# A change to a kernel

A Trainium2 kernel in raw Bass. Each change is traced through the code before it is run; then its result is given, and at the end why.

## The inputs

From the reference program:

~~~python
D_MODEL = 1024
BATCH = 1
SEQ = 256
DEPTH = 1
DEC_BATCH = 8
DEC_SEQ = 1
PAST_LEN = 2048
PAGE_SIZE = 128
D_CONV = D_MODEL
CONV_W = 3
D_SSM = D_MODEL
SSM_H = 16
SSM_GROUPS = D_SSM // SSM_H
STATE_N = 64
DT_MIN = 0.001
DT_MAX = 0.1
N_EXPERTS = 64
TOP_K = 8
N_ROUTE_GROUPS = 8
TOPK_GROUPS = 4
D_EXPERT = 256
D_SHARED = 256
ROUTED_SCALE = 2.5
LN_EPS = 1e-5
ALPHA = (2.0 * DEPTH) ** 0.25
BETA = (8.0 * DEPTH) ** -0.25
D_IN = 3 * D_CONV + D_SSM + 2 * D_MODEL
kernel_name = "hybrid_shortconv_s5_moe_decode_step"
F32 = jnp.float32
~~~

The reference program's inputs, by name, type and shape:

~~~text
x_prompt: float32 [1, 256, 1024]
x_sample: float32 [8, 1, 1024]
state_conv: float32 [1, 8, 2, 1024]
state_ssm_re: float32 [1, 8, 64, 64]
state_ssm_im: float32 [1, 8, 64, 64]
w_in: float32 [1, 1024, 6144]
b_in: float32 [1, 6144]
conv_w: float32 [1, 3, 1024]
w_conv_out: float32 [1, 1024, 1024]
a_re: float32 [1, 64, 64]
a_im: float32 [1, 64, 64]
log_dt: float32 [1, 64]
ssm_b_re: float32 [1, 64, 64, 16]
ssm_b_im: float32 [1, 64, 64, 16]
ssm_c_re: float32 [1, 64, 16, 64]
ssm_c_im: float32 [1, 64, 16, 64]
ssm_d: float32 [1, 1024]
w_glu: float32 [1, 1024, 1024]
b_glu: float32 [1, 1024]
w_ssm_out: float32 [1, 1024, 1024]
w_o: float32 [1, 1024, 1024]
ln1_g: float32 [1, 1024]
ln1_b: float32 [1, 1024]
w_router: float32 [1, 1024, 64]
router_bias: float32 [1, 64]
w_gate: float32 [1, 64, 1024, 256]
w_up: float32 [1, 64, 1024, 256]
w_down: float32 [1, 64, 256, 1024]
ws_gate: float32 [1, 1024, 256]
ws_up: float32 [1, 1024, 256]
ws_down: float32 [1, 256, 1024]
ln2_g: float32 [1, 1024]
ln2_b: float32 [1, 1024]
~~~

## The kernel

This version passes the check below. Parts that the changes do not touch are left out, as marked.

~~~python
from contextlib import ExitStack
import numpy as np
import concourse.bass as bass
from concourse import mybir
ALU = mybir.AluOpType
ACT = mybir.ActivationFunctionType
AX = mybir.AxisListType
F32 = mybir.dt.float32
I32 = mybir.dt.int32
BF16 = mybir.dt.bfloat16
P = 128
D = 1024
KC = D // P
LP = 256
NS = 8
T = LP + NS
G, H, N = 64, 16, 64
NT = G * N // P
PB = P // 32
SEG = 64
NSEG = LP // SEG
SS = NS // NSEG
ROW = SEG + SS
HC = KC // 2
E = 64
F = 256
FC = F // P
TOPK, RG, TOPG = 8, 8, 4
# ... lines 29 to 31 left out
ALPHA = 2.0 ** 0.25
TC = 3
US, CG, XC, BG, GA, GB, CONV, GLU, SSM, OUT = (i * KC for i in range(10))
STRIPS = 10 * KC
RING = 4
UNIT = 2
# ... lines 38 to 45 left out
V_LN = V_D + KC
# ... lines 47 to 58 left out
        self.eng, self.sem, self.n = eng, sem, 0
    def did(self, ins):
        ins.then_inc(self.sem, 1)
        self.n += 1
        return self.n
    def settle(self):
        self.eng.wait_ge(self.sem, self.n)
def build(nc, x_t, w_front, vecs, b_sm, c_sm, h0, conv_state, w_router, w_gu, w_dn,
          o_y, o_conv_p, o_conv_s, o_ssm_p, o_ssm_s):
    with ExitStack() as ctx:
        def sb(name, shape, dt=F32):
            return ctx.enter_context(nc.sbuf_tensor(name, shape, dt))
        def sem(name):
            return ctx.enter_context(nc.semaphore(name))
        def carve(flat, *shapes):
            at, out = 0, []
            for shape in shapes:
                n = int(np.prod(shape))
                names = "abcd"[:len(shape)]
                v = flat[:, at:at + n].rearrange(f"p ({' '.join(names)}) -> p {' '.join(names)}", **{m: k for m, k in zip(names, shape)})
                out.append(v)
                at += n
            assert at <= flat.shape[1], (at, flat.shape)
            return out
        SL = 64
        SLOTS = 4
        PAIRS = E // 2
# ... lines 86 to 97 stand in the diff
        rounds = sb("rounds", [P, 2], I32)
        idx = sb("idx", [P, 2], mybir.dt.uint32)
        xT = sb("xT", [P, KC, T])
        us = sb("us", [P, KC, T])
        cgb = sb("cgb", [P, KC, T])
        xcb = sb("xcb", [P, KC, T])
        bgb = sb("bgb", [P, KC, T])
        ring = sb("ring", [P, RING, KC, P])
        low = sb("low", [P, 6 * D])
        high = sb("high", [P, 2 * NT * T + 4096 + 2 * NT * SEG + NT * ROW + 2 * NT * 32 + 2 * NT * NS])
        b_in_sm, bb, bT = carve(low[:], (2, NT, 32), (2, NT, 32), (2, KC, P))
        c_re_neg = low[:, 5 * D:6 * D].rearrange("p (t h) -> p t h", h=32)
        gab, gbb = carve(low[:], (KC, T), (KC, T))
        xt, prod, cosT, sinT, decay, cS, h0s = carve(
# ... lines 112 to 135 stand in the diff
        tok = [P, P, NS]
        x_dram = nc.dram_tensor("x_rows_dram", [T, D], F32, kind="Internal").ap()
        tokid = small[:, 0:TC]
        router_bias = sml[0:E, 23, 0:1]
        psum = ctx.enter_context(nc.psum_tensor("banks", [P, 8, 512], F32))
        Y_BANK = (4, 7)
        s_vec, s_x, s_b, s_c, s_h0, s_cst = (sem(n) for n in ("vec_loaded", "x_loaded", "b_loaded", "c_loaded", "h0_loaded", "cst_loaded"))
        slot_loaded = [sem(f"slot{i}_loaded") for i in range(RING)]
        strips_done = sem("strips_done")
# ... lines 145 to 150 stand in the diff
        angles_ready = sem("angles_ready")
        sines_ready = sem("sines_ready")
        bb_ready = sem("bb_ready")
# ... lines 154 to 171 left out
        ssm_stored = sem("ssm_stored")
# ... lines 173 to 177 left out
        x1_ready = sem("x1_ready")
        logits_ready = sem("logits_ready")
# ... lines 180 to 189 left out
        xrow_ready = sem("xrow_ready")
        rows_stored = sem("rows_stored")
        picks_ready = sem("picks_ready")
        counted = sem("counted")
        lists_ready = sem("lists_ready")
        iotas_ready = sem("iotas_ready")
        gathers_cleared = sem("gathers_cleared")
        shared_gu = sem("shared_gu")
        shared_silu = sem("shared_silu")
        shared_h = sem("shared_h")
        shared_dn = sem("shared_dn")
        shared_used = sem("shared_used")
        gu_in = [sem(f"gu_slot{i}_loaded") for i in range(6)]
        dn_in = [sem(f"dn_slot{i}_loaded") for i in range(6)]
        dve_idx = sem("dve_idx")
        shifted = sem("positions_shifted")
        select_ready = sem("select_ready")
        selected = sem("selected")
        idx_ready = sem("idx_ready")
        gathered = [sem(f"gathered{i}") for i in range(2)]
        turned = sem("turned")
        xg_ready = sem("xg_ready")
        gu_done = sem("gu_done")
        silu_done = sem("silu_done")
        hx_ready = sem("hx_ready")
        dn_done = sem("dn_done")
        gain_ready = sem("gain_ready")
# ... lines 217 to 219 left out
        y_split = sem("y_split")
# ... lines 221 to 224 left out
        sw_ready = sem("sw_ready")
        combined = sem("combined")
        added = sem("added")
# ... lines 228 to 241 left out
        with nc.Block() as block:
# ... lines 243 to 245 left out
            def n_turns(eng):
                eng.wait_ge(lists_ready, 1)
                return eng.value_load(rounds[0:1, 0:1], min_val=TURNS, max_val=MOST)
            @block.sync
            def _(sp):
                sp.dma_start(vec[:], vecs).then_inc(s_vec, 16)
                sp.dma_start(xT[:], x_t).then_inc(s_x, 16)
                sp.dma_start(ring[:, 0], w_front[0]).then_inc(slot_loaded[0], 16)
                sp.dma_start(b_in_sm, b_sm).then_inc(s_b, 16)
                for n in range(1, RING):
                    sp.dma_start(ring[:, n], w_front[n]).then_inc(slot_loaded[n], 16)
# ... lines 257 to 263 stand in the diff
                    if n == CONV + RING:
                        sp.wait_ge(u_ready, 1)
                        sp.dma_start(o_conv_p, cgb[:, :, LP - 2:LP]).then_inc(conv_stored, 16)
                        sp.dma_start(o_conv_s[:, :, 0], cst[:, :, 1]).then_inc(conv_stored, 16)
                        sp.dma_start(o_conv_s[:, :, 1], cgb[:, :, LP:T]).then_inc(conv_stored, 16)
                    if n == GLU + 2:
                        sp.wait_ge(fin_ready, 4)
                        sp.dma_start(o_ssm_p, sml[:, 18:20]).then_inc(ssm_stored, 16)
                        sp.dma_start(o_ssm_s, h0s).then_inc(ssm_stored, 16)
                        sp.wait_ge(y_ready_ssm, KC)
# ... lines 274 to 299 stand in the diff
                        s = 2 * (1 - u) + j
                        sp.dma_start(gu[s], w_gu[bass.ds(experts[j], 1)].rearrange("o p f -> (o p) f")).then_inc(gu_in[s], 16)
                    sp.wait_ge(dn_done, it + 1)
                    for j in range(2):
                        s = 2 * (1 - u) + j
# ... lines 305 to 316 stand in the diff
                sp.wait_ge(conv_stored, 16 * 3)
                sp.wait_ge(ssm_stored, 16 * 2)
                sp.wait_ge(stored, 16 * (KC // 2))
            @block.gpsimd
# ... lines 321 to 326 stand in the diff
                pool.affine_select(out=tri[:], in_=ones[:], pattern=[[1, P]], compare_op=ALU.is_gt,
                                   fill=0.0, base=0, channel_multiplier=-1).then_inc(before_ready, 1)
                pool.wait_ge(s_c, 16)
                pool.tensor_scalar(cS[:, 1], cS[:, 1], -1.0, None, ALU.mult).then_inc(negc_ready, 1)
                for k in range(UNITS):
                    pool.wait_ge(demod_done, k + 1)
                    pool.tensor_tensor(prompt_part(0, k), half_prod(k, 0), half_prod(k, 1), ALU.add)
                    pool.tensor_tensor(prompt_part(1, k), half_prod(k, 2), half_prod(k, 3), ALU.subtract).then_inc(xt_made, 1)
# ... lines 335 to 355 left out
                def gather(u):
                    pool.sem_inc(rows_moved, 1)
                    pool.indirect_dma_start(x_rows[:, u], None, x_dram, bass.IndirectOffsetOnAxis(ap=idx[:, u:u + 1], axis=0),
                                            bounds_check=last_x, oob_is_err=False).then_inc(gathered[u], 16)
                for u in range(2):
                    pool.wait_ge(idx_ready, u + 1)
                    gather(u)
                turns = n_turns(pool)
                def gather_next(it, u):
# ... lines 365 to 376 stand in the diff
                def projected(n, out, func):
                    act.wait_ge(strips_done, n + 1)
                    act.activation(out[:, n % KC], psum[:, 5 + n % 2, 0:T], func,
# ... lines 380 to 383 left out
                for r in range(2):
                    act.activation(bT[:, r].rearrange("p (a c) s -> p a (c s)", a=2), psum[:, 2 * r:2 * r + 2, :], ACT.Copy).then_inc(bt_ready, 1)
# ... lines 386 to 410 left out
                act.activation(sml[0:1, 22, 0:1], ones[0:1, 0:1], ACT.Sigmoid)
                act.wait_ge(bias_out, 1)
                act.activation(router_bias, psum[0:E, 1, 0:1], ACT.Copy).then_inc(bias_ready, 1)
                act.wait_ge(scores_cleared, 1)
                act.wait_ge(bias_ready, 1)
                act.wait_ge(logits_scaled, 1)
                act.activation(scores_t[0:E, 0:T], logits_t[0:E], ACT.Sigmoid, bias=router_bias).then_inc(scores_ready, 1)
                for n in range(KC):
                    act.wait_ge(x1_scaled, n + 1)
# ... lines 420 to 429 stand in the diff
                    act.activation(xg[:, u].rearrange("p (b k) s -> p b (k s)", b=2), psum[:, 2:4], ACT.Copy).then_inc(xg_ready, 1)
                rows_in(0, 1)
                def visit(it, u, first=False, last=False):
                    act.wait_ge(gu_done, it + 1)
                    if not first:
                        act.wait_ge(hx_ready, it)
                    act.activation(sil_sl, psum[:, GU_BANK, 0:F], ACT.Silu).then_inc(silu_done, 1)
                    act.wait_ge(h_turned, it + 1)
                    act.activation(hT_sl.rearrange("p f s -> p (f s)"), psum[:, 7, 0:FC * 2 * SL], ACT.Copy).then_inc(hT_ready, 1)
                    if not last:
                        rows_in(1 - u, it + 2)
                    act.wait_ge(dn_done, it + 1)
                    act.wait_ge(gain_ready, it + 1)
                    act.activation(y_terms[:, 0], psum[:, 4:6].rearrange("p b f -> p (b f)"), ACT.Copy, scale=gain[:, u]).then_inc(first_term, 1)
                    act.wait_ge(rest_ready, it + 1)
                    act.activation(y_terms[:, 1], y_rest, ACT.Copy).then_inc(second_term, 1)
                visit(0, 0, first=True)
# ... lines 447 to 452 stand in the diff
                    act.wait_ge(y_scaled, n + 1)
                    act.activation(x1[:, n], x1[:, n], ACT.Identity, bias=vec[:, V_LN + 3 * KC + n:V_LN + 3 * KC + n + 1]).then_inc(y_ready, 1)
            @block.vector
            def _(dve):
                st = Steps(dve, dve_own)
                def do(ins):
                    st.did(ins)
                    st.settle()
# ... lines 461 to 552 left out
                def turned_back(k):
# ... lines 554 to 557 left out
                    for r in range(2):
# ... lines 559 to 562 left out
                        last = dve.tensor_tensor(half_prod(k, with_sin), x_in, sn, ALU.mult)
# ... lines 564 to 658 left out
                for n in range(GLU, SSM):
                    dve.wait_ge(bank_free[n % 2], n // 2 + 1)
                    dve.tensor_tensor(cgb[:, n % KC], us[:, n % KC], xcb[:, n % KC], ALU.mult).then_inc(glu_ready, 1)
# ... lines 662 to 666 left out
                    dve.tensor_tensor(bgb[:, c_], gbb[:, c_], bgb[:, c_], ALU.add).then_inc(m_ready, 1)
                for n in range(OUT, STRIPS):
                    dve.wait_ge(strips_done, n + 1)
# ... lines 670 to 679 stand in the diff
                    do(dve.reciprocal(mu[:, 1], mu[:, 0]))
                    dve.sem_inc(var_ready, 1)
                    dve.wait_ge(std_ready, nth + 1)
                    do(dve.scalar_tensor_tensor(mu[:, 2], mu[:, 1], -0.5, mu[:, 0], ALU.mult, ALU.mult))
                    do(dve.tensor_tensor(mu[:, 2], mu[:, 2], mu[:, 1], ALU.mult))
                    do(dve.scalar_tensor_tensor(mu[:, 0], mu[:, 2], 1.5, mu[:, 1], ALU.add, ALU.mult))
# ... lines 686 to 699 stand in the diff
                    dve.scalar_tensor_tensor(x1[:, n], r_[:, n], vec[:, V_LN + n:V_LN + n + 1], mu[:, 0], ALU.mult, ALU.mult).then_inc(x1_scaled, 1)
                dve.wait_ge(scores_turned, 1)
                scores_in = psum[:, 5, 0:TC * E].rearrange("p (c e) -> p c e", c=TC)
                rb = vec[:, V_RB:V_RB + E].rearrange("p (o e) -> p o e", o=1).broadcast_to([P, TC, E])
                st.did(dve.tensor_copy(scores, scores_in))
                do(dve.tensor_tensor(biased, scores_in, rb, ALU.add))
                for c in range(TC):
                    for g in range(RG):
# ... lines 708 to 729 left out
                do(dve.tensor_tensor(picked, left, masked, ALU.not_equal))
                st.did(dve.tensor_copy(pk[:, 0:2], picked[:, 0:2]))
                st.did(dve.tensor_copy(pk[0:NS, 2], picked[0:NS, 2]))
                st.settle()
                dve.sem_inc(picks_ready, 1)
                st.did(dve.tensor_scalar(left, pk, -1000.0, 1000.0, ALU.mult, ALU.add))
                do(dve.tensor_tensor(wts, scores, picked, ALU.mult))
# ... lines 737 to 749 stand in the diff
                    dve.tensor_tensor(S[:, u].rearrange("p c (j s) -> p c j s", j=2),
                                      iota.rearrange("p (c j s) -> p c j s", c=1, j=1).broadcast_to([P, TC, 2, SL]),
# ... lines 752 to 767 stand in the diff
                do(dve.tensor_reduce(cm, over, AX.X, ALU.add))
# ... lines 769 to 791 stand in the diff
                    dve.tensor_copy(gain[:, u], meta[:, u, 0:1]).then_inc(gain_ready, 1)
                    if not last:
                        dve.wait_ge(selected, it + 1)
                        dve.wait_ge(shifted, it + 2)
                        select(u, (it + 2) % PAIRS, it + 3)
# ... lines 797 to 808 stand in the diff
                        dve.wait_ge(sw_ready, it + 1)
                        dve.wait_ge(gain_ready, it + 1)
                        indices(u, it * 3 + 6)
                    dve.wait_ge(first_term, it + 1)
                    dve.scalar_tensor_tensor(y_rest, psum[:, 4:6].rearrange("p b f -> p (b f)"), gain[:, u], y_terms[:, 0], ALU.mult, ALU.subtract).then_inc(rest_ready, 1)
                    dve.wait_ge(rest_ready, it + 1)
                    dve.wait_ge(second_term, it + 1)
                    dve.tensor_tensor(y_terms[:, 2], y_rest, y_terms[:, 1], ALU.subtract).then_inc(y_split, 1)
                visit(0, 0)
# ... lines 818 to 828 stand in the diff
                    dve.scalar_tensor_tensor(x1[:, n], acc[:, n], vec[:, V_LN + 2 * KC + n:V_LN + 2 * KC + n + 1], mu[:, 0], ALU.mult, ALU.mult).then_inc(y_scaled, 1)
            @block.tensor
            def _(pe):
                pe.wait_ge(s_x, 16)
                def strip(n, rhs, rhs_ready=None, between=None):
# ... lines 834 to 836 left out
                    for k in range(KC):
                        if rhs_ready is not None:
                            pe.wait_ge(rhs_ready, k + 1)
                        ins = pe.matmul(psum[:, 5 + n % 2, 0:T], ring[:, n % RING, k], rhs[:, k], start=(k == 0), stop=(k == KC - 1))
# ... lines 841 to 844 left out
                def state_inputs(k, r):
# ... lines 846 to 850 left out
                    for j in range(UNIT):
                        i = (UNIT * k + j) % PB
                        rows = slice(32 * i, 32 * i + 32)
                        ins = pe.matmul(psum[:, 2 * r + j, 0:T], bT[rows, r, c, :], us[rows, c, :], start=True, stop=True)
                    ins.then_inc(bx_ready, 1)
                def outputs(c):
# ... lines 857 to 864 left out
                    for r in range(2):
                        for i in range(PB):
                            ins = pe.matmul(y_prompt[32 * i:32 * i + 32], (c_re_neg, cS[:, 1])[r][:, PB * c + i], with_sine(c, i // UNIT, r)[:, :, i % UNIT],
                                            start=False, stop=(r == 1))
                    ins.then_inc(y_ready_ssm, 1)
                for n in range(US, CG):
                    if n == TURN_AT:
                        pe.wait_ge(ident_ready, 1)
                        pe.wait_ge(bb_ready, 1)
                        for r in range(2):
                            for c in range(KC):
                                ins = pe.transpose(psum[:, 2 * r + c // 4, (c % 4) * P:(c % 4) * P + P],
# ... lines 877 to 909 left out
                def sum_squares(nth):
                    for k in range(KC):
                        pe.wait_ge(squared, nth * KC + k + 1)
                        ins = column_sum(k, sq, SQUARE_BANK[nth])
                    ins.then_inc(stat_out, 1)
                pe.wait_ge(router_loaded, 16)
                for k in range(KC):
                    ins = pe.matmul(psum[0:E, 1, 0:1], wr[:, k], vec[:, V_LN + KC + k:V_LN + KC + k + 1], start=(k == 0), stop=(k == KC - 1))
# ... lines 918 to 920 left out
                for k in range(KC):
                    ins = pe.matmul(psum[0:E, 0, 0:T], wr_g[:, k], r_[:, k], start=(k == 0), stop=(k == KC - 1))
                ins.then_inc(logits_ready, 1)
                def turn_scores():
                    pe.wait_ge(scores_ready, 1)
                    for c in range(TC):
                        ins = pe.transpose(psum[:, 5, c * E:c * E + E], scores_t[0:E, c * P:c * P + P], ident[0:E, 0:E])
# ... lines 928 to 953 stand in the diff
                    ins.then_inc(selected, 1)
                def turn(u):
# ... lines 956 to 989 stand in the diff
                        pe.wait_ge(gu_in[slots[j]], loaded[j])
                    for k in range(KC):
                        for j in range(2):
                            ins = pe.matmul(psum[SL * j:SL * j + SL, GU_BANK, :], xg[:, u, k, SL * j:SL * j + SL], gu[slots[j]][:, k],
                                            start=(k == 0), stop=(k == KC - 1))
                    ins.then_inc(gu_done, 1)
                    if before is not None:
                        pe.wait_ge(y_split, it)
                        pe.wait_ge(sw_ready, it)
                        combine(1 - u, before)
                    pe.wait_ge(hx_ready, it + 1)
                    for f in range(FC):
                        ins = pe.transpose(psum[:, 7, f * P:f * P + P], h_sl[:, f * P:f * P + P], ident[:])
                    ins.then_inc(h_turned, 1)
                    if gathers is not None:
                        pe.wait_ge(gathered[1 - u], gathers)
# ... lines 1006 to 1012 stand in the diff
                    if before is not None:
                        pe.wait_ge(added, before + (KC + 1))
                    for h in range(2):
                        for f in range(FC):
                            for j in range(2):
                                ins = pe.matmul(psum[SL * j:SL * j + SL, 4 + h, :], hT_sl[:, f, SL * j:SL * j + SL],
                                                dn[slots[j]][:, f, h * 512:h * 512 + 512], start=(f == 0), stop=(f == FC - 1))
                    ins.then_inc(dn_done, 1)
                visit(0, 0, (4, 5), (16, 16), gathers=16)
# ... lines 1022 to 1041 stand in the diff
                sum_of_layer(KC - 1).then_inc(stat_out, 1)
                sum_squares(1)
def kernel(x_prompt, x_sample, state_conv, state_ssm_re, state_ssm_im,
# ... lines 1045 to 1115 left out
~~~

## The check

Each version is built for the chip and then run in the instruction-level simulator with its race detector on. The run must end, and the outputs must be finite and agree with the reference within bounds. A version can fail by a data race, a semaphore race, a deadlock, NaN or inf, wrong values, a read of memory that it has not written, or a refusal by the build. The simulator fills memory that was never written with NaN and refuses most reads of bytes that still belong to an earlier tile.

## Change 1, to the kernel above

~~~diff
--- before.py
+++ after.py
@@ -86,12 +86,15 @@
         BIG = float(1 << 20)
         GU_BANK = 0
         SUM_BANKS = (1, 4, 5)
-        MEAN_BANK, SQUARE_BANK = (4, 7), (7, 0)
-        SHARED_BANKS = (7, 4, 2, 3)
+        MEAN_BANK, SQUARE_BANK = (4, 7), (7, 2)
+        SHARED_BANKS = (7, 6, 2, 3)
+        LAST_BANKS = (1, 2, 3, 6, 0, 4, 5, 1)
         vec = sb("vec", [P, NV])
         ident = sb("ident", [P, P])
         ones = sb("ones", [P, P])
         tri = sb("tri", [P, P])
+        tri16 = sb("tri16", [P, P], BF16)
+        ones16 = sb("ones16", [P, P], BF16)
         mu = sb("mu", [P, 3, T])
         sml = sb("sml", [P, 24, NT])
         cst = sb("cst", [P, KC, 2, NS])
@@ -112,24 +115,27 @@
             high[:], (2, NSEG, NT, ROW), (2, 4, UNIT * LP), (NT, SEG), (NT, SEG), (NT, ROW), (2, NT, 32), (2, NT, NS))
         x_rows, xg, y_flat = carve(low[:], (2, D), (2, KC, P), (2 * D,))
         y_terms, = carve(y_flat.bitcast(BF16)[:, 0:3 * D], (3, D))
-        hT, sil = carve(y_flat, (FC, T), (FC, T))
-        y_rest, hT_sl, h_sl, sil_sl = carve(cgb[:].rearrange("p k t -> p (k t)"), (D,), (FC, 2 * SL), (F,), (F,))
-        gu_ring, dn_ring, wr, gu_4 = carve(high[:], (SLOTS, KC, 2 * F), (SLOTS, FC, D), (KC, E), (KC, 2 * F))
-        xrow, = carve(gu_4.rearrange("p k f -> p (k f)"), (TC, D))
-        scores, rt, top8, cmp, before, scores_t, logits_t = carve(
-            ring[:].rearrange("p s k m -> p (s k m)"),
-            (TC, E), (5, TC, E), (TC, RG, 8), (TC, RG, RG), (RG, RG), (TC * P,), (T,))
+        hT, sil = carve(x_rows.rearrange("p u d -> p (u d)"), (FC, T), (FC, T))
+        hT_sl, h_sl, sil_sl = carve(mu[:].rearrange("p a t -> p (a t)"), (FC, 2 * SL), (F,), (F,))
+        gu_ring, dn_ring, y_rest, _, gu_4 = carve(high[:], (SLOTS, KC, 2 * F), (SLOTS, FC, D), (D,), (64,), (KC, 2 * F))
+        wr = y_rest[:, 0:KC * E].rearrange("p (k e) -> p k e", k=KC)
+        xrow = [y_flat[:, 0:D], y_flat[:, D:2 * D], y_rest]
+        scores, rt, top8, cmp, before, scores_t = carve(
+            xg.rearrange("p u k s -> p (u k s)"),
+            (TC, E), (5, TC, E), (TC, RG, 8), (TC, RG, RG), (RG, RG), (TC * P,))
         gu_5, = carve(ring[:].rearrange("p s k m -> p (s k m)"), (KC, 2 * F))
         dn_4, = carve(bgb[:].rearrange("p k t -> p (k t)"), (FC, D))
         dn_5, = carve(us[:].rearrange("p k t -> p (k t)"), (FC, D))
         gu = [gu_ring[:, i] for i in range(SLOTS)] + [gu_4, gu_5]
         dn = [dn_ring[:, i] for i in range(SLOTS)] + [dn_4, dn_5]
-        val_flat, pos, s_flat, iota, pk, small, group, token_no, sw_flat = carve(
-            xT[:].rearrange("p k t -> p (k t)"), (TC * E * 3,), (TC, E), (2 * TC * SL,), (SL,), (TC, E), (64,), (3, TC, RG), (T,), (T,))
+        val_flat, pos, s_flat, iota, pk_flat, small, group, token_no, sw_flat = carve(
+            xT[:].rearrange("p k t -> p (k t)"), (TC * E * 3,), (TC, E), (2 * TC * SL,), (SL,), (TC * E,), (64,), (3, TC, RG), (T,), (T,))
         val, = carve(val_flat.bitcast(BF16), (TC, E, 2, 3))
         S, = carve(s_flat.bitcast(BF16), (2, TC, 2 * SL))
         sw, = carve(sw_flat.bitcast(BF16), (2, T))
+        pk, = carve(pk_flat.bitcast(BF16), (TC, E))
         wr_g = y_flat[:, D:D + KC * E].rearrange("p (k e) -> p k e", k=KC)
+        logits_t = y_flat[:, D + KC * E:D + KC * E + T]
         meta, dest, gain = carve(sml[:].rearrange("p a t -> p (a t)"), (2, 2), (2, 1), (2, 1))
         r_, x1, sq = xcb[:], cgb[:], us[:]
         acc = xcb[:]
@@ -145,6 +151,11 @@
         bank_free = [sem(f"bank{i}_free") for i in range(2)]
         ident_ready = sem("ident_ready")
         before_ready = sem("before_ready")
+        tri_ready = sem("tri_ready")
+        acc_ready = sem("acc_ready")
+        weights_ready = sem("weights_ready")
+        weights_out = sem("weights_out")
+        weights_read = sem("weights_read")
         scores_cleared = sem("scores_cleared")
         pool_own = sem("pool_own")
         dve_own = sem("dve_own")
@@ -257,7 +268,7 @@
                 sp.dma_start(h0s, h0).then_inc(s_h0, 16)
                 sp.dma_start(cst[:], conv_state).then_inc(s_cst, 16)
                 sp.dma_start(cS, c_sm).then_inc(s_c, 16)
-                parts = [("gu", E, 3), ("dn", E, 3), ("gu", 2, 0), ("gu", 3, 1), ("dn", 2, 0), ("dn", 3, 1), ("gu", 4, 2), ("dn", 4, 2)]
+                parts = [("gu", 2, 0), ("dn", 2, 0), ("gu", 3, 1), ("dn", 3, 1), ("gu", 0, 4), ("dn", 4, 2), ("gu", 4, 2), ("dn", 5, 3)]
                 for n in range(RING, STRIPS):
                     sp.wait_ge(strips_done, n - RING + 1)
                     sp.dma_start(ring[:, n % RING], w_front[n]).then_inc(slot_loaded[n % RING], 16)
@@ -274,26 +285,27 @@
                         sp.dma_start(wr, w_router).then_inc(router_loaded, 16)
                     if n > GLU + 2 and n % 2 == 0 and parts:
                         kind, e, s = parts.pop(0)
+                        if s == 4:
+                            sp.wait_ge(ssm_stored, 16 * 2)
                         if kind == "gu":
                             sp.dma_start(gu[s], w_gu[e]).then_inc(gu_in[s], 16)
                         else:
                             sp.dma_start(dn[s], w_dn[e]).then_inc(dn_in[s], 16)
                 sp.wait_ge(strips_done, STRIPS)
+                sp.dma_start(gu[5], w_gu[1]).then_inc(gu_in[5], 16)
                 sp.dma_start(dn[4], w_dn[0]).then_inc(dn_in[4], 16)
+                sp.dma_start(gu[3], w_gu[5]).then_inc(gu_in[3], 16)
                 sp.wait_ge(stat_out, 2)
                 sp.dma_start(dn[5], w_dn[1]).then_inc(dn_in[5], 16)
                 for c in range(TC):
                     sp.wait_ge(xrow_ready, c + 1)
-                    sp.dma_start(x_dram[c * P:c * P + tok[c]], xrow[0:tok[c], c]).then_inc(rows_stored, 16)
-                sp.wait_ge(rows_stored, 16 * TC)
-                sp.dma_start(gu[4], w_gu[0]).then_inc(gu_in[4], 16)
-                turns = n_turns(sp)
+                    sp.dma_start(x_dram[c * P:c * P + tok[c]], xrow[c][0:tok[c]]).then_inc(rows_stored, 16)
+                sp.wait_ge(lists_ready, 1)
                 refills = sp.value_load(rounds[0:1, 1:2], min_val=TURNS - 1, max_val=MOST - 1)
-                sp.dma_start(gu[5], w_gu[1]).then_inc(gu_in[5], 16)
-                sp.wait_ge(shared_gu, 2 * FC)
-                sp.dma_start(gu[3], w_gu[5]).then_inc(gu_in[3], 16)
-                sp.wait_ge(shared_dn, KC)
-                sp.dma_start(dn[3], w_dn[5]).then_inc(dn_in[3], 16)
+                sp.wait_ge(gu_done, 1)
+                sp.dma_start(gu[4], w_gu[E]).then_inc(gu_in[4], 16)
+                sp.wait_ge(dn_done, 1)
+                sp.dma_start(dn[4], w_dn[E]).then_inc(dn_in[4], 16)
                 def refill(it, experts):
                     sp.wait_ge(gu_done, it + 1)
                     for j in range(2):
@@ -305,12 +317,10 @@
                         sp.dma_start(dn[s], w_dn[bass.ds(experts[j], 1)].rearrange("o p f -> (o p) f")).then_inc(dn_in[s], 16)
                 u = 1
                 refill(1, [6, 7])
-                all_gathered = sp.snap(turns * 16 + 32)
                 with sp.Fori(0, refills) as q:
                     for u in (0, 1):
                         it = q * 2 + (2 + u)
                         refill(it, [(q * 4 + (8 + 2 * u + j)) % E for j in range(2)])
-                sp.wait_ge(gathered[0], all_gathered)
                 for h in range(KC // 2):
                     sp.wait_ge(y_ready, 2 * h + 2)
                     sp.dma_start(o_y[:, 2 * h:2 * h + 2], x1[:, 2 * h:2 * h + 2]).then_inc(stored, 16)
@@ -321,6 +331,7 @@
             def _(pool):
                 st = Steps(pool, pool_own)
                 st.did(pool.memset(ones[:], 1.0))
+                st.did(pool.memset(ones16[:], 1.0))
                 st.settle()
                 pool.affine_select(out=ident[:], in_=ones[:], pattern=[[-1, P]], compare_op=ALU.is_equal,
                                    fill=0.0, base=0, channel_multiplier=1).then_inc(ident_ready, 1)
@@ -365,12 +376,13 @@
                     pool.wait_ge(idx_ready, it + 3)
                     pool.wait_ge(turned, it + 1)
                     gather(u)
-                gather_next(0, 0)
                 with pool.Fori(0, turns) as q:
-                    for u in (1, 0):
-                        gather_next(q * 2 + (2 - u), u)
+                    for u in range(2):
+                        gather_next(q * 2 + u, u)
             @block.scalar
             def _(act):
+                act.wait_ge(before_ready, 1)
+                act.activation(tri16[:], tri[:], ACT.Copy).then_inc(tri_ready, 1)
                 act.wait_ge(angles_ready, 1)
                 act.activation(sml[:, 8:10], sml[:, 8:10], ACT.Sin).then_inc(sines_ready, 1)
                 act.wait_ge(s_vec, 16)
@@ -420,10 +432,11 @@
                     act.activation(x1[:, n], x1[:, n], ACT.Identity, bias=vec[:, V_LN + KC + n:V_LN + KC + n + 1]).then_inc(x1_ready, 1)
                 for c in range(TC):
                     act.wait_ge(xrow_turned, c + 1)
-                    act.activation(xrow[0:tok[c], c], psum[0:tok[c], 2 * (c % 2):2 * (c % 2) + 2].rearrange("p b f -> p (b f)"), ACT.Copy).then_inc(xrow_ready, 1)
-                act.wait_ge(shared_gu, 2 * FC)
-                for f in range(FC):
-                    act.activation(sil[:, f], psum[:, SHARED_BANKS[f], 0:T], ACT.Silu).then_inc(shared_silu, 1)
+                    act.activation(xrow[c][0:tok[c]], psum[0:tok[c], 2 * (c % 2):2 * (c % 2) + 2].rearrange("p b f -> p (b f)"), ACT.Copy).then_inc(xrow_ready, 1)
+                act.wait_ge(logits_ready, 1)
+                for n in range(KC):
+                    act.wait_ge(x1_ready, n + 1)
+                    act.activation(acc[:, n], x1[:, n], ACT.Copy, scale=ALPHA).then_inc(acc_ready, 1)
                 turns = n_turns(act)
                 def rows_in(u, it):
                     act.wait_ge(turned, it)
@@ -447,6 +460,9 @@
                 with act.Fori(0, turns) as q:
                     for u in (1, 0):
                         visit(q * 2 + (2 - u), u)
+                act.wait_ge(shared_gu, 2 * FC)
+                for f in range(FC):
+                    act.activation(sil[:, f], psum[:, SHARED_BANKS[f], 0:T], ACT.Silu).then_inc(shared_silu, 1)
                 visit(turns * 2 + 1, 1, last=True)
                 squares(1, acc)
                 for n in range(KC):
@@ -670,10 +686,12 @@
                     dve.scalar_tensor_tensor(xcb[:, n % KC], xT[:, n % KC], ALPHA, psum[:, 5 + n % 2, 0:T], ALU.mult, ALU.add).then_inc(bank_free[n % 2], 1)
                 for b in range(2):
                     dve.wait_ge(bank_free[b], STRIPS // 2)
-                def norm(nth, src):
+                def norm(nth, src, meanwhile=None):
                     dve.wait_ge(stat_out, 2 * nth + 1)
                     for n in range(KC):
                         dve.scalar_tensor_tensor(src[:, n], psum[:, MEAN_BANK[nth], 0:T], -1.0 / D, src[:, n], ALU.mult, ALU.add).then_inc(centered, 1)
+                    if meanwhile is not None:
+                        meanwhile()
                     dve.wait_ge(centered, KC * (nth + 1))
                     dve.wait_ge(stat_out, 2 * nth + 2)
                     do(dve.tensor_scalar(mu[:, 0], psum[:, SQUARE_BANK[nth], 0:T], 1.0 / D, EPS, ALU.mult, ALU.add))
@@ -686,14 +704,15 @@
                 biased, masked, left, picked, wts = (rt[:, i] for i in range(5))
                 gs, rank, cnt = (group[:, i] for i in range(3))
                 total, cm, over = small[:, 30:33], small[:, 33:34], small[:, 34:38]
-                dve.memset(scores_t, 0.5).then_inc(scores_cleared, 1)
-                dve.wait_ge(iotas_ready, 2)
-                st.did(dve.memset(pk, 0.0))
-                st.did(dve.tensor_copy(val[:, :, :, 1, 0], tokid[:, 0:1].rearrange("p (c o) -> p c o", o=1).broadcast_to([P, TC, E])))
-                st.did(dve.memset(val[:, :, :, 1, 2], 0.0))
-                for c in range(TC):
-                    st.did(dve.memset(val[:, c, :, 1, 1], float(P * c)))
-                norm(0, r_)
+                def constants():
+                    dve.memset(scores_t, 0.5).then_inc(scores_cleared, 1)
+                    dve.wait_ge(iotas_ready, 2)
+                    st.did(dve.memset(pk, 0.0))
+                    st.did(dve.tensor_copy(val[:, :, :, 1, 0], tokid[:, 0:1].rearrange("p (c o) -> p c o", o=1).broadcast_to([P, TC, E])))
+                    st.did(dve.memset(val[:, :, :, 1, 2], 0.0))
+                    for c in range(TC):
+                        st.did(dve.memset(val[:, c, :, 1, 1], float(P * c)))
+                norm(0, r_, meanwhile=constants)
                 dve.wait_ge(logits_ready, 1)
                 dve.tensor_tensor(logits_t[0:E], psum[0:E, 0, 0:T], mu[0:E, 0], ALU.mult).then_inc(logits_scaled, 1)
                 for n in range(KC):
@@ -737,13 +756,8 @@
                 do(dve.tensor_reduce(total, wts, AX.X, ALU.add))
                 do(dve.reciprocal(total, total))
                 do(dve.tensor_scalar(total, total, ROUTED_SCALE, None, ALU.mult))
-                do(dve.tensor_tensor(wts, wts, total.rearrange("p (c o) -> p c o", o=1).broadcast_to([P, TC, E]), ALU.mult))
-                for term in range(2):
-                    do(dve.tensor_copy(val[:, :, :, 0, term], wts))
-                    do(dve.tensor_tensor(wts, wts, val[:, :, :, 0, term], ALU.subtract))
-                do(dve.tensor_copy(val[:, :, :, 0, 2], wts))
                 dve.wait_ge(counted, 1)
-                st.did(dve.tensor_tensor(pos, psum[:, 6, 0:TC * E].rearrange("p (c e) -> p c e", c=TC), left, ALU.add))
+                do(dve.tensor_tensor(pos, psum[:, 6, 0:TC * E].rearrange("p (c e) -> p c e", c=TC), left, ALU.add))
                 do(dve.tensor_reduce(cm, psum[:, 6, TC * E:TC * E + E], AX.X, ALU.max))
                 def select(u, pair, nth):
                     p2 = pos[:, :, bass.ds(pair * 2, 2)]
@@ -752,16 +766,24 @@
                                       p2.rearrange("p c (j s) -> p c j s", s=1).broadcast_to([P, TC, 2, SL]), ALU.is_equal).then_inc(select_ready, 1)
                     dve.wait_ge(select_ready, nth)
                     dve.tensor_scalar(p2, p2, -float(SL), None, ALU.add).then_inc(shifted, 1)
+                def number(u, base):
+                    dve.wait_ge(dve_idx, base + 2)
+                    dve.tensor_scalar(dest[:, u], meta[:, u, 1:2], 0.0, BIG, ALU.is_equal, ALU.mult).then_inc(dve_idx, 1)
+                    dve.wait_ge(dve_idx, base + 3)
+                    dve.scalar_tensor_tensor(idx[:, u:u + 1], meta[:, u, 1:2], -1.0, dest[:, u], ALU.add, ALU.add).then_inc(idx_ready, 1)
                 def indices(u, base):
                     for j in range(2):
                         h = slice(SL * j, SL * j + SL)
                         dve.tensor_reduce(meta[h, u], psum[h, 6, 6 * j:6 * j + 6].rearrange("p (q v) -> p q v", q=2), AX.X, ALU.add).then_inc(dve_idx, 1)
-                    dve.wait_ge(dve_idx, base + 2)
-                    dve.tensor_scalar(dest[:, u], meta[:, u, 1:2], 0.0, BIG, ALU.is_equal, ALU.mult).then_inc(dve_idx, 1)
-                    dve.wait_ge(dve_idx, base + 3)
-                    dve.scalar_tensor_tensor(idx[:, u:u + 1], meta[:, u, 1:2], -1.0, dest[:, u], ALU.add, ALU.add).then_inc(idx_ready, 1)
+                    number(u, base)
                 for u in range(2):
                     select(u, u, u + 1)
+                for u in range(2):
+                    dve.wait_ge(selected, u + 1)
+                    for j in range(2):
+                        h = slice(SL * j, SL * j + SL)
+                        dve.tensor_reduce(meta[h, u, 1:2], psum[h, 6, 3 * j:3 * j + 3], AX.X, ALU.add).then_inc(dve_idx, 1)
+                    number(u, 3 * u)
                 for i in range(4):
                     st.did(dve.tensor_scalar(over[:, i:i + 1], cm, float(SL * (i + 1)), None, ALU.is_gt))
                 st.settle()
@@ -769,23 +791,25 @@
                 st.did(dve.tensor_scalar(rounds[:, 0:1], cm, float(PER_ROUND), float(TURNS), ALU.mult, ALU.add))
                 do(dve.tensor_scalar(rounds[:, 1:2], cm, float(PER_ROUND), float(TURNS - 1), ALU.mult, ALU.add))
                 dve.sem_inc(lists_ready, 1)
+                do(dve.tensor_tensor(wts, wts, total.rearrange("p (c o) -> p c o", o=1).broadcast_to([P, TC, E]), ALU.mult))
+                for term in range(2):
+                    do(dve.tensor_copy(val[:, :, :, 0, term], wts))
+                    do(dve.tensor_tensor(wts, wts, val[:, :, :, 0, term], ALU.subtract))
+                do(dve.tensor_copy(val[:, :, :, 0, 2], wts))
+                dve.sem_inc(weights_ready, 1)
                 for u in range(2):
-                    dve.wait_ge(selected, u + 1)
-                    indices(u, 3 * u)
-                for f in range(FC):
-                    dve.wait_ge(shared_silu, f + 1)
-                    dve.wait_ge(shared_gu, FC + f + 1)
-                    dve.tensor_tensor(hT[:, f], sil[:, f], psum[:, SHARED_BANKS[FC + f], 0:T], ALU.mult).then_inc(shared_h, 1)
+                    dve.wait_ge(weights_out, u + 1)
+                    for j in range(2):
+                        h = slice(SL * j, SL * j + SL)
+                        dve.tensor_reduce(meta[h, u, 0:1], psum[h, 6, 3 * j:3 * j + 3], AX.X, ALU.add).then_inc(weights_read, 1)
                 turns = n_turns(dve)
-                for n in range(KC):
-                    dve.wait_ge(shared_dn, n + 1)
-                    dve.scalar_tensor_tensor(acc[:, n], x1[:, n], ALPHA, psum[:, 4 + n % 2, 0:T], ALU.mult, ALU.add).then_inc(shared_used, 1)
                 dve.wait_ge(numbers_ready, 1)
-                dve.wait_ge(shared_used, KC)
+                dve.wait_ge(acc_ready, KC)
+                dve.wait_ge(weights_read, 4)
                 dve.sem_inc(added, 1)
-                def add(n, first):
+                def add(n, first, bank):
                     dve.wait_ge(combined, first + (n + 1))
-                    dve.tensor_tensor(acc[:, n], acc[:, n], psum[:, SUM_BANKS[n % 3], 0:T], ALU.add).then_inc(added, 1)
+                    dve.tensor_tensor(acc[:, n], acc[:, n], psum[:, bank, 0:T], ALU.add).then_inc(added, 1)
                 def visit(it, u, before=None, last=False):
                     dve.wait_ge(idx_ready, it + 1)
                     dve.tensor_scalar(sw[:, u], token_no, meta[:, u, 1:2], None, ALU.is_equal).then_inc(sw_ready, 1)
@@ -797,12 +821,12 @@
                     if before is not None:
                         dve.wait_ge(added, before + 1)
                         for n in range(2):
-                            add(n, before)
+                            add(n, before, SUM_BANKS[n % 3])
                     dve.wait_ge(silu_done, it + 1)
                     dve.tensor_tensor(h_sl, sil_sl, psum[:, GU_BANK, F:2 * F], ALU.mult).then_inc(hx_ready, 1)
                     if before is not None:
                         for n in range(2, KC):
-                            add(n, before)
+                            add(n, before, SUM_BANKS[n % 3])
                     if not last:
                         dve.wait_ge(selected, it + 3)
                         dve.wait_ge(turned, it + 1)
@@ -818,11 +842,15 @@
                 with dve.Fori(0, turns) as q:
                     for u in (1, 0):
                         visit(q * 2 + (2 - u), u, before=q * (2 * KC) + KC * (1 - u))
+                for f in range(FC):
+                    dve.wait_ge(shared_silu, f + 1)
+                    dve.wait_ge(shared_gu, FC + f + 1)
+                    dve.tensor_tensor(hT[:, f], sil[:, f], psum[:, SHARED_BANKS[FC + f], 0:T], ALU.mult).then_inc(shared_h, 1)
                 visit(turns * 2 + 1, 1, before=turns * (2 * KC), last=True)
                 last = dve.snap(turns * (2 * KC) + KC)
                 dve.wait_ge(added, last + 1)
                 for n in range(KC):
-                    add(n, last)
+                    add(n, last, LAST_BANKS[n])
                 dve.wait_ge(added, last + (KC + 1))
                 norm(1, acc)
                 for n in range(KC):
@@ -928,26 +956,27 @@
                     ins.then_inc(scores_turned, 1)
                 def shared_in(f):
                     for k in range(KC):
-                        if f == 0:
-                            pe.wait_ge(x1_ready, k + 1)
-                            if k == KC // 2:
-                                turn_scores()
-                        ins = pe.matmul(psum[:, SHARED_BANKS[f], 0:T], gu[3][:, k, f * P:f * P + P], x1[:, k], start=(k == 0), stop=(k == KC - 1))
+                        ins = pe.matmul(psum[:, SHARED_BANKS[f], 0:T], gu[4][:, k, f * P:f * P + P], x1[:, k], start=(k == 0), stop=(k == KC - 1))
                     ins.then_inc(shared_gu, 1)
-                pe.wait_ge(gu_in[3], 16)
-                shared_in(0)
+                turn_scores()
                 for c in range(TC):
                     if c == 2:
                         pe.wait_ge(xrow_ready, 1)
                     for k in range(KC):
+                        if c == 0:
+                            pe.wait_ge(x1_ready, k + 1)
                         ins = pe.transpose(psum[0:tok[c], 2 * (c % 2) + k // 4, (k % 4) * P:(k % 4) * P + P], x1[:, k, c * P:c * P + tok[c]], ident[:])
                     ins.then_inc(xrow_turned, 1)
-                shared_in(1)
+                pe.wait_ge(tri_ready, 1)
                 pe.wait_ge(picks_ready, 1)
                 for c in range(TC + 1):
                     for b in range(min(c + 1, TC)):
-                        ins = pe.matmul(psum[:, 6, c * E:c * E + E], tri[:] if b == c else ones[:], pk[:, b], start=(b == 0), stop=(b == min(c, TC - 1)))
+                        ins = pe.matmul(psum[:, 6, c * E:c * E + E], tri16[:] if b == c else ones16[:], pk[:, b], start=(b == 0), stop=(b == min(c, TC - 1)))
                 ins.then_inc(counted, 1)
+                def select_part(u, q, out):
+                    for c in range(TC):
+                        ins = pe.matmul(psum[:, 6, 0:6], S[:, u, c], val[:, c, u * 2:u * 2 + 2, q], start=(c == 0), stop=(c == TC - 1))
+                    ins.then_inc(out, 1)
                 def select(u, pair):
                     for c in range(TC):
                         ins = pe.matmul(psum[:, 6, 0:12], S[:, u, c], val[:, c, bass.ds(pair * 2, 2)].rearrange("p e q v -> p (e q v)"), start=(c == 0), stop=(c == TC - 1))
@@ -956,34 +985,32 @@
                     for k in range(KC):
                         ins = pe.transpose(psum[:, 2 + k // 4, (k % 4) * P:(k % 4) * P + P], x_rows[:, u, k * P:k * P + P], ident[:])
                     ins.then_inc(turned, 1)
-                pe.wait_ge(xrow_ready, TC)
                 for u in range(2):
-                    shared_in(2 + u)
                     pe.wait_ge(select_ready, u + 1)
                     if u:
                         pe.wait_ge(idx_ready, u)
-                    select(u, u)
-                pe.wait_ge(shared_h, FC)
-                pe.wait_ge(dn_in[3], 16)
-                for n in range(KC):
-                    if n > 1:
-                        pe.wait_ge(shared_used, n - 1)
-                    for f in range(FC):
-                        ins = pe.matmul(psum[:, 4 + n % 2, 0:T], dn[3][:, f, n * P:n * P + P], hT[:, f], start=(f == 0), stop=(f == FC - 1))
-                    ins.then_inc(shared_dn, 1)
-                turns = n_turns(pe)
+                    select_part(u, 1, selected)
+                pe.wait_ge(weights_ready, 1)
+                pe.wait_ge(idx_ready, 2)
+                for u in range(2):
+                    pe.wait_ge(weights_read, 2 * u)
+                    select_part(u, 0, weights_out)
+                pe.wait_ge(xrow_ready, TC)
                 pe.wait_ge(gathered[0], 16)
                 turn(0)
-                pe.wait_ge(shared_used, KC)
-                def combine_chunk(n, u):
+                turns = n_turns(pe)
+                def combine_chunk(n, u, bank, shared=False):
                     for term in range(3):
-                        ins = pe.matmul(psum[:, SUM_BANKS[n % 3], 0:T], y_terms[:, term, n * P:n * P + P], sw[:, u], start=(term == 0), stop=(term == 2))
+                        ins = pe.matmul(psum[:, bank, 0:T], y_terms[:, term, n * P:n * P + P], sw[:, u], start=(term == 0 and not shared), stop=(term == 2))
                     ins.then_inc(combined, 1)
                 def combine(u, first):
                     for n in range(KC):
                         if n > 2:
                             pe.wait_ge(added, first + (n - 1))
-                        combine_chunk(n, u)
+                        combine_chunk(n, u, SUM_BANKS[n % 3])
+                def shared_down(n):
+                    for f in range(FC):
+                        pe.matmul(psum[:, LAST_BANKS[n], 0:T], dn[4][:, f, n * P:n * P + P], hT[:, f], start=(f == 0), stop=False)
                 def visit(it, u, slots, loaded, before=None, gathers=None):
                     pe.wait_ge(xg_ready, it + 1)
                     for j in range(2):
@@ -1006,7 +1033,13 @@
                         turn(1 - u)
                         pe.wait_ge(select_ready, it + 3)
                         pe.wait_ge(idx_ready, it + 2)
+                        pe.wait_ge(weights_read, 4)
                         select(u, (it + 2) % PAIRS)
+                    if gathers is None:
+                        pe.wait_ge(shared_h, FC)
+                        pe.wait_ge(dn_in[4], 32)
+                        shared_down(1)
+                        shared_down(2)
                     for j in range(2):
                         pe.wait_ge(dn_in[slots[j]], loaded[j])
                     pe.wait_ge(hT_ready, it + 1)
@@ -1022,20 +1055,29 @@
                 with pe.Fori(0, turns) as q:
                     n = q * 16 + 16
                     visit(q * 2 + 1, 1, (0, 1), (n, n), before=q * (2 * KC), gathers=q * 16 + 32)
-                    visit(q * 2 + 2, 0, (2, 3), (n, q * 16 + 32), before=q * (2 * KC) + KC, gathers=q * 16 + 32)
-                n = turns * 16 + 16
-                visit(turns * 2 + 1, 1, (0, 1), (n, n), before=turns * (2 * KC))
+                    visit(q * 2 + 2, 0, (2, 3), (n, n), before=q * (2 * KC) + KC, gathers=q * 16 + 32)
+                n = pe.snap(turns * 16 + 16)
                 pairs = pe.snap(turns * 2 + 2)
                 last = pe.snap(turns * (2 * KC) + KC)
-                pe.wait_ge(y_split, pairs)
-                pe.wait_ge(sw_ready, pairs)
+                pe.wait_ge(gu_in[4], 32)
+                pe.wait_ge(xg_ready, pairs)
+                for f in range(2 * FC):
+                    shared_in(f)
+                visit(turns * 2 + 1, 1, (0, 1), (n, n), before=turns * (2 * KC))
                 def sum_of_layer(k):
                     pe.wait_ge(added, last + (k + 2))
                     return column_sum(k, acc, MEAN_BANK[1])
+                for n in (3, 4, 0):
+                    shared_down(n)
+                pe.wait_ge(y_split, pairs)
+                pe.wait_ge(sw_ready, pairs)
                 for n in range(KC):
-                    if n > 2:
-                        pe.wait_ge(added, last + (n - 1))
-                    combine_chunk(n, 1)
+                    if n in (3, 4):
+                        shared_down(n + 2)
+                    if n == 5:
+                        pe.wait_ge(added, last + 2)
+                        shared_down(7)
+                    combine_chunk(n, 1, LAST_BANKS[n], shared=True)
                     if n > 1:
                         sum_of_layer(n - 2)
                 sum_of_layer(KC - 2)
~~~

### Trace

**Step 1. The hunks, in order.**
- Banks and constants: SQUARE_BANK becomes (7, 2), SHARED_BANKS (7, 6, 2, 3), LAST_BANKS (1, 2, 3, 6, 0, 4, 5, 1). New bf16 `tri16` and `ones16`.
- Aliases: `hT`/`sil` into `x_rows`; `hT_sl`/`h_sl`/`sil_sl` into `mu`; `y_rest`, `wr`, `xrow[2]` and `gu_4` in `high`; `xrow[0..1]` and `logits_t` in `y_flat`; routing scratch in `xg`; `pk` bf16.
- Semaphores tri_ready, acc_ready, weights_ready, weights_out, weights_read.
- Sync: load order changes, shared weights go into slot 4 after visit 0, the `all_gathered` wait is removed.
- Pool: `ones16`, one gather fewer.
- Scalar: `tri16`, `acc` copy, shared Silu moved behind the loop.
- Vector: `constants`, `number`, split index and weight reads, shared product moved behind the loop, `add` takes a bank.
- Tensor: `select_part`, `shared_in` between loop and last visit, `shared_down` accumulated with the last combine.

**Step 2. Does `high` still hold its carve?** The allocation is 16896+4096+4096+2112+2048+512 = 29760. The new carve is 16384+8192+1024+64+4096 = 29760, an exact fit. `gu_4` starts at 25664 and covers the ends of `decay`, `cS` and `h0s`. The queue waited for `y_ready_ssm` at KC at n=58. The load of `gu[4]` comes at n=68 behind `sp.wait_ge(ssm_stored, 16 * 2)`, so the h0s store has landed.

**Step 3. Smaller carves.** `xg` scratch: 192+960+192+192+64+384 = 1984 of 2048. `mu`: 256·3 = 768 of 792. `hT`+`sil` = 1056 of 2048. `logits_t` ends at 1800 of 2048. The writer of `before` is in omitted lines.

**Step 4. `xrow[1]` covers `wr_g` and `logits_t`.** ACT writes it after `xrow_turned` 2. PE issues those transposes after the logits matmuls and after `turn_scores`, which waits for `scores_ready`. Matmuls complete in program order, and `scores_ready` shows that `logits_t` was read. Both old readers are finished.

**Step 5. Routing scratch against `xg`.** `wts` is at 960..1152 and is used after `lists_ready`. ACT fills `xg[:, 0]` after `turned` 1. PE reaches `turn(0)` only past `pe.wait_ge(weights_ready, 1)`, incremented after the last use of `wts`.

**Step 6. bf16 counting.** `pk` holds 0 or 1, and `tri16` and `ones16` are exact in bf16 with sums in fp32, so counts to 264 are exact. `ones16` settles before `tri`, and `before_ready` then `tri_ready` carry the order to PE. `select_part` has a [P,2,3] moving operand against 6 output columns, the same element count.

**Step 7. Gather counts.** Pool now does 2+2·turns gathers, one per visit. `gathered[0]` ends at 16·(1+turns), and PE's largest wait in the loop, q=turns-1, is q·16+32 = the same. `gathered[1]` matches too. `x_rows` is idle before `sil` is written, since `turn(1)` precedes `shared_in` on PE and `shared_gu` gates ACT.

**Step 8. Weight slots.** Visit 0 uses slots 4 and 5 at 16. Slots 0 and 1 start at 16, and the refill for it=1 gives 32, as q=1 wants. Slot 3 no longer carries a shared load, so (n, n) is right. Slot 4 reloads after `gu_done` 1 and `dn_done` 1; the 32 waits match.

**Step 9. Banks of `shared_in`.** After visit it=2·turns PE waits for `gu_in[4]` at 32 and `xg_ready` at 2·turns+2, then writes banks 7, 6, 2, 3. Bank 7 was read by ACT for `hT_ready`, waited in the visit. Banks 2 and 3 were read by ACT for `xg_ready`, also waited.

**Step 10. Who still reads bank 6?** Visit 2·turns has `gathers` set, so PE runs `select(u, (it + 2) % PAIRS)`, writing `psum[:, 6, 0:12]` and raising `selected` to 2·turns+3. On DVE that visit has `last=False`, so it waits for `selected` at it+3 and runs `indices`, whose `tensor_reduce` reads `psum[h, 6, 6 * j:6 * j + 6]` on all partitions. Its completion is shown by `dve_idx` or `idx_ready` = 2·turns+3.

**Step 11. Does anything bring that completion to PE before `shared_in(1)`?** The candidates:
- `idx_ready, it + 2` before `select` covers only the earlier pair.
- `added, before + (KC + 1)` is met by the eight adds, which DVE issues before `dve.wait_ge(selected, it + 3)`.
- `hT_ready` follows `hx_ready`, also before the reductions.
- `xg_ready` at 2·turns+2 comes from ACT's `rows_in`, which waits only for `turned`.
- `dn_in` and `gu_in[4]` come from the sync queue, gated by PE counts.
- `y_split` for this visit does follow `indices` on DVE, but PE waits for it only inside the next visit, after all four `shared_in`.

With turns = t: PE may run the dn matmuls, `shared_in(0)`, then `shared_in(1)` writing bank 6 columns 0:264, while DVE has not read columns 0:12. Same bank, same quadrants, a write against a read. The Trainium skill's PSUM page says two engines on one bank and quadrant at once raise a collision and calls for a semaphore guard by bank. The old code put nothing into bank 6 after its last select, so this access is new.

**Step 12. Could the extra pair be skipped?** DVE's loop ends with `visit(q * 2 + 2, 0)` and the default `last=False`; PE's ends with `gathers=q * 16 + 32`. Both act on it. The loops are per engine and show no barrier. The values are unused downstream, so the harm is the unordered access, not the sum.

**Step 13. The last combine.** `shared_down(1)` and `(2)` use banks 2 and 3 after `shared_h` FC. Banks 6, 0 and 1 are free by `shared_h`, `hx_ready` and `added`. Banks 4 and 5 follow `y_split` at pairs. The second use of bank 1 waits for `added` last+2, so chunk 0 has been added. Each start=True precedes its own start=False chain. No cycle appears: ACT and DVE both handle the shared product before their last visit.

**Step 14. Weighing.** Space, counts, values and liveness hold on the printed lines. The bank 6 reuse has no ordering edge to DVE's final `indices`. DVE probably finishes first in time, since the dn matmuls lie between, but a detector that judges by semaphore order should report it. The forecast is a data race on PSUM bank 6 at the start of the shared expert stage.

Verdict before the run: it fails with a data race (chance of passing: 23 in 100).

### Result

The version failed with a data race.

~~~text
PsumBankConflict: PSUM bank conflict (core 0): PE WRITE(banks) and the earlier DVE READ(banks) both use PSUM bank 6, partitions 0-31, and nothing orders them: the earlier instruction is DVE instruction #1119 and engine PE is only synchronized with DVE instructions through #1118.
Prior Instruction I-1804 : DVE TensorReduce wait:S[gain_ready]>=R[DVE_tmp_1667] out=[dt.float32@sml_set:[[768, 64], [1, 2]]] in=[dt.float32@banks_set+3072:[[4096, 64], [3, 2], [1, 3]]] op=AluOpType.add axis=AxisListType.X  update:S[dve_idx]++1
Current Instruction I-3480 :  PE Matmult out=[dt.float32@banks_set+3072:[[4096, 128], [1, 264]]] in=[dt.float32@cgb_set:[[2112, 128], [1, 264]], dt.float32@high_set+25792:[[29760, 128], [1, 128]]] start_tensor_calc=True stop_tensor_calc=False tile_size=(128, 128) tile_position=(0, 0) 
~~~

## Trying a fix

Step 11, building on step 10, found this fault. The current PE Matmult, 264 columns wide with weights from `high` offset 25792 (25664 + 128), is `shared_in(1)`. The earlier DVE TensorReduce #1119, over 64 partitions of bank 6, belongs to the final `indices`; PE is synchronized only through #1118.

~~~diff
--- before.py
+++ after.py
@@ -1062,4 +1062,5 @@
                 pe.wait_ge(gu_in[4], 32)
                 pe.wait_ge(xg_ready, pairs)
+                pe.wait_ge(idx_ready, pairs + 1)
                 for f in range(2 * FC):
                     shared_in(f)
~~~

`idx_ready` starts at 2 and gains one per visit with `last=False`, so after visit 2·turns it is 2·turns+3, or `pairs + 1`. That increment follows both reductions through `dve_idx`. DVE reaches it after `selected` and `turned`, both raised earlier by PE, so no cycle appears. The other bank handovers, recounted, hold. The risk left is a later fault in omitted lines or in the final accumulation, which the stopped run never reached. Chance of passing: 85 in 100.

The patched version passed the check.

The run confirms that the wait removes the reported race and that no later check failed; the patched version was not run on a chip. It cures the fault: PE now waits for the final `indices`. The wait stands before the whole shared loop, so it also holds back `shared_in(0)`, which writes bank 7 and does not need it. Placed just before `shared_in(1)`, it would keep that overlap.

## Why change 1 failed

The Trainium skill's PSUM page gives the rule: accesses of two engines to one bank and quadrant must be ordered. It says an actual overlap raises an error on the chip. On PE, eight dn matmuls and `shared_in(0)` lie between the last select and the write, but none of the waits there follows the DVE read, so the distance orders nothing. Before the change the shared products used (7, 4, 2, 3) ahead of the loop, and no printed line wrote bank 6 after the last select.

The trace in hindsight. Steps 10 and 11 decided it, and both hold. The recounts hold too: 29760 for the `high` carve, `selected` and `idx_ready` at 2·turns+3, and four `shared_in` before the `y_split` wait. Step 2 is loose in one place: `gu_4` from 25664 covers the end of `decay` (25088 to 27200) and all of `cS` and `h0s`, not only their ends, which changes nothing in its conclusion.

Step 3 left the writer of `before` to omitted lines. Step 14's remark that DVE probably finishes first is a timing guess that the runs do not test. The pass of the patched version, which keeps everything else, supports the closures of steps 2 to 9 and 13 in the simulator only.

To carry over. When work is moved behind a software-pipelined loop and given a PSUM bank the loop uses, check that its first write there is ordered after the last access of every other engine to that bank and quadrant. That includes the read of a surplus result which the last trip still produces.
